# A change to a kernel

A Trainium2 kernel in raw Bass. Each change is traced through the code before it is run; then its result is given, and at the end why.

## The inputs

From the reference program:

~~~python
D_MODEL = 1024
BATCH = 1
SEQ = 512
DEPTH = 2
M_HEADS = 4
M_HEAD_DIM = D_MODEL // 8
M_WIDTH = M_HEADS * M_HEAD_DIM
M_CHUNK = 64
DA_HEADS = 4
DA_HEAD_DIM = D_MODEL // 16
DA_V_DIM = 2 * DA_HEAD_DIM
DA_QK_WIDTH = DA_HEADS * 2 * DA_HEAD_DIM
DA_WIDTH = DA_HEADS * DA_V_DIM
Q_BLOCK = 128
REL_BUCKETS = 32
REL_MAX_DIST = 128
CONV_WIDTH = 3
CONV_DIM = D_MODEL
MOE_GROUPS = 4
EXPERTS_PER_GROUP = 4
N_EXPERTS = MOE_GROUPS * EXPERTS_PER_GROUP
EXPERT_TOP_K = 2
EXPERT_FF = D_MODEL // 2
NORM_EPS = 1e-6
N_EVEN_LAYERS = (DEPTH + 1) // 2
N_ODD_LAYERS = DEPTH // 2
EVEN_SPLITS = [M_WIDTH, M_WIDTH, M_WIDTH, M_WIDTH, M_HEADS, M_HEADS, DA_QK_WIDTH, DA_QK_WIDTH, DA_WIDTH]
EVEN_IN = sum(EVEN_SPLITS)
kernel_name = "hybrid_mlstm_diffattn_shortconv_hmoe"
_drawn_inputs = setup_inputs
def setup_inputs(seed: int = 0) -> dict:
    key = jax.random.key(seed)
    ks = iter(jax.random.split(key, 32))
    nrm = lambda shape, s: jax.random.normal(next(ks), shape, jnp.float32) * s
    D = D_MODEL
    fg_base = jnp.linspace(3.0, 6.0, M_HEADS, dtype=jnp.float32)
    return {
        "x": nrm((BATCH, SEQ, D), 1.0),
        "rel_bias": nrm((REL_BUCKETS, DA_HEADS), 0.5),
        "norm_mix": 1.0 + nrm((DEPTH, D), 0.02),
        "norm_ffn": 1.0 + nrm((DEPTH, D), 0.02),
        "norm_final": 1.0 + nrm((D,), 0.02),
        "w_in_even": nrm((N_EVEN_LAYERS, D, EVEN_IN), D ** -0.5),
        "w_out_even": nrm((N_EVEN_LAYERS, M_WIDTH + DA_WIDTH, D), (M_WIDTH + DA_WIDTH) ** -0.5),
        "m_igate_b": nrm((N_EVEN_LAYERS, M_HEADS), 0.1),
        "m_fgate_b": fg_base[None, :] + nrm((N_EVEN_LAYERS, M_HEADS), 0.1),
        "m_head_norm": 1.0 + nrm((N_EVEN_LAYERS, M_WIDTH), 0.02),
        "lam_q1": nrm((N_EVEN_LAYERS, DA_HEAD_DIM), 0.1),
        "lam_k1": nrm((N_EVEN_LAYERS, DA_HEAD_DIM), 0.1),
        "lam_q2": nrm((N_EVEN_LAYERS, DA_HEAD_DIM), 0.1),
        "lam_k2": nrm((N_EVEN_LAYERS, DA_HEAD_DIM), 0.1),
        "da_subln": 1.0 + nrm((N_EVEN_LAYERS, DA_V_DIM), 0.02),
        "w_in_odd": nrm((N_ODD_LAYERS, D, 3 * CONV_DIM), D ** -0.5),
        "conv_w": nrm((N_ODD_LAYERS, CONV_WIDTH, CONV_DIM), CONV_WIDTH ** -0.5),
        "w_out_odd": nrm((N_ODD_LAYERS, CONV_DIM, D), CONV_DIM ** -0.5),
        "router_group_w": nrm((DEPTH, D, MOE_GROUPS), D ** -0.5),
        "router_group_b": nrm((DEPTH, MOE_GROUPS), 0.01),
        "router_expert_w": nrm((DEPTH, D, N_EXPERTS), D ** -0.5),
        "router_expert_b": nrm((DEPTH, N_EXPERTS), 0.01),
        "exp_w_gate": nrm((DEPTH, N_EXPERTS, D, EXPERT_FF), D ** -0.5),
        "exp_w_up": nrm((DEPTH, N_EXPERTS, D, EXPERT_FF), D ** -0.5),
        "exp_w_down": nrm((DEPTH, N_EXPERTS, EXPERT_FF, D), EXPERT_FF ** -0.5),
    }
def setup_inputs(seed=0):
    import zlib
    import numpy as np
    out = dict(_drawn_inputs(seed))
    spreads = {}
    factors = {'norm_final': 23.765,
     'm_igate_b': 64.0,
     'm_head_norm': 15.016,
     'lam_q1': 6.454,
     'router_group_b': 14.236,
     'router_expert_b': 42.384,
     'lam_q2': 2.754,
     'da_subln': 4.356,
     'norm_ffn': 4.067}
    for name, (base, spread) in spreads.items():
        noise = np.random.default_rng([zlib.crc32(name.encode()), seed]).standard_normal(out[name].shape)
        drawn = base * np.exp(spread * noise) if base else spread * noise
        out[name] = __import__('jax').numpy.asarray(drawn.astype(out[name].dtype))
    for name, factor in factors.items():
        out[name] = (out[name] * factor).astype(out[name].dtype)
    return out
~~~

## The kernel

This version passes the check below. Parts that the changes do not touch are left out, as marked.

~~~python
from contextlib import ExitStack
import numpy as np
import concourse.bass as bass
from concourse import mybir
ALU = mybir.AluOpType
ACT = mybir.ActivationFunctionType
AX = mybir.AxisListType.X
F32 = mybir.dt.float32
F16 = mybir.dt.float16
I32 = mybir.dt.int32
F32R = mybir.dt.float32r
P = 128
D = 1024
T = 512
TT = T // P
KD = D // P
HEADS = 4
# ... lines 18 to 30 left out
PIECE = 4
# ... lines 32 to 34 left out
EVEN_PIECES, ODD_PIECES, EXPERT_PIECES = 9, 8, 3
MOE_BASE = [EVEN_PIECES, EVEN_PIECES + EXPERT_PIECES * E + ODD_PIECES]
ODD_BASE = EVEN_PIECES + EXPERT_PIECES * E
# ... lines 38 to 46 left out
def hybrid_trunk(nc, A, out):
    ctx = ExitStack()
    with ctx:
        def sb(name, shape, dt=F32):
            return ctx.enter_context(nc.sbuf_tensor(name, shape, dt))
        def sem(name):
            return ctx.enter_context(nc.semaphore(name))
        x_sb = sb("x_sb", [P, TT, D])
        hT_flat = sb("hT", [P, 2 * KD * T], F32R)
# ... lines 56 to 72 left out
        subln = sb("subln", [P, 1])
        minus_half = sb("minus_half", [P, TT])
        st = sb("st", [P, 88])
        overflow_flag = sb("overflow_flag", [P, 2], I32)
        def part(lo, *shape):
            n = int(np.prod(shape))
            v = arena[:, lo:lo + n]
            if len(shape) == 1:
                return v
            names = "abcd"[:len(shape)]
            return v.rearrange(f"p ({' '.join(names)}) -> p {' '.join(names)}", **dict(zip(names, shape)))
        hT = hT_flat[:, :].rearrange("p (s k n) -> p s k n", s=2, k=KD)
        xgT = hT_flat[:, 0:4096].rearrange("p (u s k c) -> p u s k c", u=2, s=2, k=KD)
        actT = hT_flat[:, 4096:6144].rearrange("p (u s k c) -> p u s k c", u=2, s=2, k=KF)
        q_cat = part(0, KD, T)
        dkT = part(4096, HEADS, T)
        moT = part(4096, HEADS, T)
        dv = part(6144, TT, T)
        head_row = part(8192, HEADS, P)[0:HEADS]
        neg_m_row = part(8704, T)[0:HEADS, :]
        bias_sb = part(9216, 2, T)
# ... lines 94 to 99 stand in the diff
        aT = xs[:, 2048:3072].rearrange("p (b k) -> p b k", b=2)
        post = xs[:, 3072:4096].rearrange("p (b k) -> p b k", b=2)
# ... lines 102 to 105 left out
        def decay(h, j, lo=0, hi=None):
# ... lines 107 to 123 left out
        sg = part(10240, FF)
        act_h = part(10752, FF)
        y_sb = part(11264, 2, D)
        rt = arena[:, 13312:14352]
        ps = ctx.enter_context(nc.psum_tensor("ps", [P, 8, 512], F32))
        h_dram = nc.dram_tensor("h_rows_dram", (T, D), F32, kind="Internal").ap()
# ... lines 130 to 136 stand in the diff
        first_half_turned, first_half_act, first_half_dve = sem("first_half_turned"), sem("first_half_act"), sem("first_half_dve")
        tr_full = sem("tr_full")
# ... lines 139 to 144 left out
        hi_ready, lo_ready = sem("hi_ready"), sem("lo_ready")
        chunk_done = sem("chunk_done")
        gates_hi, gates_split = sem("gates_hi"), sem("gates_split")
        cat_hi, cat_split = sem("cat_hi"), sem("cat_split")
# ... lines 149 to 153 left out
        job_full, job_act, job_dve = sem("job_full"), sem("job_act"), sem("job_dve")
        lam_sum, lam_exp, subln_ready = sem("lam_sum"), sem("lam_exp"), sem("subln_ready")
        o_unit = sem("o_unit")
        s_full, s_biased, s_max = sem("s_full"), sem("s_biased"), sem("s_max")
        e_ready, a_ready, a_turned, aT_ready = sem("e_ready"), sem("a_ready"), sem("a_turned"), sem("aT_ready")
        o_full, o_square, o_normed = sem("o_full"), sem("o_square"), sem("o_normed")
        on_turned, cat_ready = sem("on_turned"), sem("cat_ready")
# ... lines 161 to 163 left out
        norm_rstd, o_sums, o_rstd = sem("norm_rstd"), sem("o_sums"), sem("o_rstd")
        m_sums, m_rstd = sem("m_sums"), sem("m_rstd")
        m_normed, m_turned, m_cat = sem("m_normed"), sem("m_turned"), sem("m_cat")
        out_full, out_added = sem("out_full"), sem("out_added")
# ... lines 168 to 179 left out
        dve_step, act_step, pool_step = sem("dve_step"), sem("act_step"), sem("pool_step")
# ... lines 181 to 187 left out
        def cols(w, c, n=512):
            return w[:, c:c + n].rearrange("(k p) n -> p k n", p=P)
# ... lines 190 to 231 left out
        def _(sp):
            def load(piece, src, i=None):
                rows = src.shape[1] // 2
                for half in range(2):
                    n = 2 * piece + half
                    if n >= RING:
                        sp.wait_ge(lo_ready, plus(2 * (n - RING) + 2, i, 24))
                    sp.dma_start(ring[:, n % RING, :].rearrange("p (k n) -> p k n", k=rows),
                                 src[:, half * rows:(half + 1) * rows, :]).then_inc(slot_landed[n % RING], 16)
# ... lines 241 to 270 left out
            for t in range(TT):
                sp.dma_start(x_sb[:, t, :], A["x"][0, t * P:(t + 1) * P, :]).then_inc(x_loaded[t], 16)
            for k, c in enumerate(even_cols):
# ... lines 274 to 281 stand in the diff
                    overflow(0)
                    sp.wait_ge(y_back_loaded[TT - 1], 32)
                load(ODD_BASE + k, cols(w_odd, c))
            for half in range(2):
                load(ODD_BASE + 6 + half, cols(A["w_out_odd"][0], half * 512))
# ... lines 287 to 306 left out
        slot_tok = rt[:, 600:616].bitcast(I32)
        back_idx = rt[:, 616:624].bitcast(I32)
# ... lines 309 to 315 stand in the diff
        UNITS = HEADS * TT
# ... lines 317 to 323 stand in the diff
            return j % 2 == 0 or j >= EARLY
        def jobs_before(j, on_act):
            return sum(act_job(i) == on_act for i in range(j))
# ... lines 327 to 332 left out
        def at_start(p):
            return PIECE * p + 6
        def at_last_job(p):
            return PIECE * p + 8
# ... lines 337 to 342 left out
        def step_chunk(l, e):
            return PIECE * (MOE_BASE[l] + (3 * e - 1 if e else 0))
        @block.gpsimd
        def _(pool):
# ... lines 347 to 372 left out
            def rstd(dst, src, n, width, ready):
                g.tensor_scalar(dst, src, 1.0 / width, EPS, ALU.mult, ALU.add).then_inc(pool_step, 1)
# ... lines 375 to 377 left out
            def norm(n):
                for t in range(TT):
                    pool.wait_ge(sumsq_ready, n * TT + t + 1)
                    rstd(st[:, 4 + t:5 + t], st[:, t:t + 1], 1, D, norm_rstd)
# ... lines 382 to 393 left out
            for h in range(HEADS):
                if h + 2 < HEADS:
                    pool.wait_ge(s_biased, TT * (h + 1))
# ... lines 397 to 402 stand in the diff
                pool.wait_ge(m_exp, h + 1)
                for j in range(TT):
                    last = g.affine_select(out=decay(h, j, 0, P), in_=decay(h, j, 0, P), compare_op=ALU.is_ge, fill=0.0, base=0,
# ... lines 406 to 419 stand in the diff
                    pool.wait_ge(h_ready, (2 * l + 1) * TT + t + 1)
                    pool.dma_start(h_dram[t * P:(t + 1) * P, :], h_rows[:, t, :]).then_inc(h_stored, 16)
# ... lines 422 to 443 left out
                with pool.If(pool.value_load(overflow_flag[0:1, l:l + 1], min_val=0, max_val=1) > 0):
                    with pool.Fori(0, E * OVER) as it:
                        pool.wait_ge(o["idx"], it + 1)
                        pool.sem_inc(o["gathers"], 1)
# ... lines 448 to 458 left out
        def _(act):
            s = nc.scalar
            split = [0]
            def splits(upto, i=None):
                for c in range(split[0], min(upto, CHUNKS)):
                    n = c // 2
                    act.wait_ge(slot_landed[n % RING], plus(16 * (n // RING + 1), i, 32))
                    if c >= SPLIT_RING:
                        act.wait_ge(chunk_done, plus(c - SPLIT_RING + 1, i, 24))
                    s.copy(hi_of(c), raw(c)).then_inc(hi_ready, 1)
                    split[0] = c + 1
            def job(j):
# ... lines 471 to 473 left out
                if kind == 0:
                    ins = s.copy(dv[:, i, :], src)
                elif kind == 1:
                    ins = s.copy(q_cat[:, HEADS + i, :], src)
                elif kind == 2:
                    ins = s.copy(dkT[:, i, :], src)
                elif kind == 3:
                    ins = s.copy(q_cat[:, i, :], src)
                elif kind == 4:
                    ins = s.activation(mkT[:, i, :], src, ACT.Copy, scale=float(P) ** -0.5)
                elif kind == 5:
# ... lines 485 to 504 stand in the diff
                        act.wait_ge(x_ready, (n - 1) * TT + t + 1)
                    if n or t:
# ... lines 507 to 515 stand in the diff
                    copy(0)
                    splits(2)
                    copy(1)
                    splits(PIECE)
                    copy(2)
                    splits(at_start(0))
# ... lines 522 to 528 left out
            act.dma_start(gain[:, :], A["norm_mix"][0].partition_broadcast(P)).then_inc(first_gain_loaded, 16)
# ... lines 530 to 540 left out
            s.activation(st[:, 10:12], st[:, 8:10], ACT.Exp).then_inc(lam_exp, 1)
            job(8)
            act.wait_ge(gate_rows_ready, 1)
            s.activation(gate_rows[0:HEADS, 2, :], gate_rows[0:HEADS, 2, :], ACT.Exp, scale=-1.0).then_inc(act_step, 1)
            act.wait_ge(act_step, 1)
            s.activation(gate_rows[0:HEADS, 2, :], gate_rows[0:HEADS, 2, :], ACT.Ln, bias=1.0).then_inc(gate_act, 1)
            job(10)
            act.wait_ge(gate_rows_ready, 2)
            s.activation(gate_rows[0:HEADS, 7, :], gate_rows[0:HEADS, 7, :], ACT.Exp).then_inc(gate_act, 1)
            splits(at_last_job(2))
            splits(at_start(3))
            def soft(u):
                n = (u % TT + 1) * P
                act.wait_ge(s_max, u + 1)
                for m in range(2):
                    c = 2 * (u % 2) + m
                    s.activation(e_maps[:, u % 2, m, 0:n], e_maps[:, u % 2, m, 0:n], ACT.Exp,
                                 bias=st[:, 16 + c:17 + c], accum_out=st[:, 20 + c:21 + c]).then_inc(e_ready, 1)
            def copy_aT(u):
                n = (u % TT + 1) * P
                act.wait_ge(a_turned, u + 1)
                if u >= 2:
                    act.wait_ge(o_unit, u - 1)
                s.copy(aT[:, u % 2, 0:n], ps[:, 4, 0:n]).then_inc(aT_ready, 1)
            def cat(k, l=0):
                s.copy(hT[:, 0, k, :], (yT if l else q_cat)[:, k, :]).then_inc(cat_hi, 1)
            def weights_exp(h):
# ... lines 568 to 623 stand in the diff
                       ps[:, 5, :].rearrange("p (k c) -> p k c", k=4)[:, :, 0:CAP]).then_inc(first_half_act, 1)
                act.wait_ge(xg_turned, E * l + 1)
# ... lines 626 to 631 left out
            def silu(n, gate_done, first=False):
                act.wait_ge(chunk_done, gate_done)
# ... lines 634 to 640 left out
            def copy_y(u, down_done, stored_before):
                act.wait_ge(chunk_done, down_done)
# ... lines 643 to 649 left out
            def experts(l):
# ... lines 651 to 654 left out
                s.activation(g_exp, g_exp, ACT.Exp).then_inc(route_exp, 1)
# ... lines 656 to 692 left out
                with act.If(act.value_load(overflow_flag[0:1, l:l + 1], min_val=0, max_val=1) > 0):
# ... lines 694 to 700 stand in the diff
            splits(at_start(ODD_BASE))
            for p in range(ODD_BASE, ODD_BASE + 6):
                half, kind = divmod(p - ODD_BASE, 3)
                for i in range(4 if kind == 0 else 0):
                    j = half * 12 + i
# ... lines 706 to 715 left out
            for k in range(KD):
                act.wait_ge(odd_y, k + 1)
                cat(k, 1)
            p = ODD_BASE + 6
# ... lines 720 to 726 stand in the diff
        def _(dve):
            v = nc.vector
            done = [0]
            def link(ins):
                done[0] += 1
                ins.then_inc(dve_step, 1)
                dve.wait_ge(dve_step, done[0])
            def bc(ap, axis, *shape):
                return ap.unsqueeze(axis).broadcast_to(list(shape))
            split = [0]
            def splits(upto, i=None):
                for c in range(split[0], min(upto, CHUNKS)):
                    dve.wait_ge(hi_ready, plus(c + 1, i, 24))
                    v.tensor_tensor(lo_of(c), raw(c), hi_of(c).bitcast(F32), ALU.subtract).then_inc(lo_ready, 1)
                    split[0] = c + 1
            def cat(k, n, l=0):
                dve.wait_ge(cat_hi, KD * l + n + 1)
                v.tensor_tensor(hT[:, 1, k, :], (yT if l else q_cat)[:, k, :], hT[:, 0, k, :].bitcast(F32),
                                ALU.subtract).then_inc(cat_split, 1)
            def scaled(n, t):
                if t == 0 and n == 0:
                    dve.wait_ge(first_gain_loaded, 16)
                elif t == 0:
                    dve.wait_ge(gain_loaded, 16 * n)
                dve.wait_ge(norm_rstd, n * TT + t + 1)
                row, h_row, gains = x_sb[:, t, :], h_rows[:, t, :], gain[:, :]
                if n % 2:
                    row, gains = (a.rearrange("q (p k) -> q p k", k=KD) for a in (row, gains))
                    h_row = h_row.rearrange("q (k p) -> q p k", k=KD)
                ins = v.scalar_tensor_tensor(out=h_row, in0=row, scalar=st[:, 4 + t:5 + t],
                                             in1=gains, op0=ALU.mult, op1=ALU.mult)
                ins.then_inc(h_ready, 1)
            def low_part(n, t):
                b, cs = turn_bank(n, t), slice(t * P, (t + 1) * P)
# ... lines 761 to 763 left out
            def norm(n, finish_x=None, ahead=0, copies=True):
                if finish_x and ahead:
                    finish_x(0)
                for t in range(TT):
                    if finish_x and t + ahead < TT:
                        finish_x(t + ahead)
                    scaled(n, t)
                    if copies and t and n:
                        low_part(n, t - 1)
                if n == 0:
                    low_part(n, 0)
                    splits(2)
                    low_part(n, 1)
                    splits(PIECE)
                    low_part(n, 2)
                    splits(at_start(0))
                    low_part(n, 3)
                elif copies:
                    low_part(n, TT - 1)
            def job(j):
                kind, i = j // 4, j % 4
                dst = (dv[:, i, :], q_cat[:, HEADS + i, :], dkT[:, i, :])[kind]
                dve.wait_ge(job_full, j + 1)
                v.tensor_copy(dst, ps[:, job_bank(j), :]).then_inc(job_dve, 1)
# ... lines 788 to 863 left out
            def rows4(ap):
                return ap.rearrange("p (i c) -> p i c", i=TT)
            def weights_arg(h):
                dve.wait_ge(m_row_full, h + 1)
                if h >= 2:
                    dve.wait_ge(mo_full, h - 1)
                elif h == 0:
                    dve.wait_ge(a_turned, UNITS)
                else:
                    dve.wait_ge(o_unit, UNITS)
                for j in range(TT):
                    n = T - j * P
                    last = v.tensor_scalar(decay(h, j), ps[:, 3, j * P:T], a_col[:, j, h:h + 1], 0.0,
                                           ALU.add, ALU.min)
                last.then_inc(m_arg, 1)
# ... lines 879 to 886 left out
            def head_out(h):
# ... lines 888 to 892 left out
                link(v.scalar_tensor_tensor(out=den, in0=o4[:, :, :, P], scalar=-1.0, in1=thr, op0=ALU.mult, op1=ALU.max))
                link(v.tensor_tensor(den, o4[:, :, :, P], den, ALU.max))
                link(v.reciprocal(st[:, 72:76], st[:, 72:76]))
                link(v.tensor_tensor(out4, o4[:, :, :, 0:P], bc(den, 3, P, 2, 2, P), ALU.mult))
                link(v.tensor_reduce(st[:, 76:80], rows4(post[:, 0, :]), AX, ALU.add))
# ... lines 898 to 962 stand in the diff
                gl, el = lg[:, t, 0:GROUPS], lg[:, t, GROUPS:NR]
                cand, score, first = wide[:, t, :], e_score[:, t, :], picks[:, 0, t, :]
                best = [low[:, t, k:k + 1] for k in range(3)]
                link(v.tensor_tensor(lg[:, t, :], ps[:, LOGIT_BANK[t], t * NR:(t + 1) * NR], b_route[:, l, :], ALU.add))
                link(v.tensor_reduce(top_g[:, t:t + 1], gl, AX, ALU.max))
# ... lines 968 to 984 left out
                v.scalar_tensor_tensor(out=member[:, t, :], in0=cand, scalar=best[2], in1=first,
                                       op0=ALU.is_equal, op1=ALU.add).then_inc(picks_ready, 1)
            def route_pair(l):
# ... lines 988 to 990 left out
                cand, score, first = wide[:, pair, :], e_score[:, pair, :], picks[:, 0, pair, :]
# ... lines 992 to 1017 left out
                v.tensor_tensor(member[:, pair, :], cand, first, ALU.add).then_inc(picks_ready, 2)
# ... lines 1019 to 1033 left out
            def select(g, tiles):
                for t in tiles:
                    ins = v.tensor_tensor(sel[:, t, 4 * g:4 * g + 4, 0:CAP], bc(place[:, t, 4 * g:4 * g + 4], 2, P, 4, CAP),
# ... lines 1037 to 1041 left out
            def keep_ranks(l):
                dve.wait_ge(rank_full, (TT + 1) * (l + 1))
# ... lines 1044 to 1057 stand in the diff
                for g in range(2):
                    select(g, (0, 1))
                scaled(n, 3)
# ... lines 1061 to 1066 left out
                v.tensor_tensor(g_exp, lg[:, :, 0:GROUPS], bc(top_g, 2, P, TT, GROUPS), ALU.subtract).then_inc(route_arg, 1)
                v.tensor_tensor(prob[:, 0, :], top_v[:, 1, :], top_v[:, 0, :], ALU.subtract).then_inc(route_arg, 1)
            def combine(l, t):
                dve.wait_ge(y_back_loaded[t], 32 * (l + 1))
                for k in range(2):
                    ins = v.scalar_tensor_tensor(out=x_sb[:, t, :], in0=y_back[:, t, k, :], scalar=top_w[:, t, k:k + 1],
# ... lines 1073 to 1075 left out
                ins.then_inc(x_ready, 1)
# ... lines 1077 to 1247 left out
        def _(pe):
            mm = nc.tensor.matmul
            def turn_h(n, t):
                pe.wait_ge(h_ready, n * TT + t + 1)
                reuse = 2 if n else 3
                if t >= reuse:
                    pe.wait_ge(tr_act, tiles_copied(n, t - reuse, True))
                    pe.wait_ge(tr_dve, tiles_copied(n, t - reuse, False))
                for b in range(2):
                    for k in range(4):
                        c = 4 * b + k
                        last = nc.tensor.transpose(ps[:, turn_bank(n, t) + b, k * P:(k + 1) * P],
                                                   h_rows[:, t, c * P:(c + 1) * P], ident[:, :])
                    last.then_inc(tr_full, 1)
            def norm(n):
                for t in range(TT):
                    turn_h(n, t)
# ... lines 1265 to 1270 left out
            def mm3(out, a, b, start, stop):
                mm(out, a[0], b[0], start=start, stop=False)
                mm(out, a[1], b[0], start=False, stop=False)
                return mm(out, a[0], b[1], start=False, stop=stop)
            def w_rows(c, row, cs=slice(0, 512), width=512):
                return [part_of(c)[:, row * width + cs.start:row * width + cs.stop] for part_of in (hi_of, lo_of)]
            def project(p, i, out, operands, full, order=range(KD), before_k=None):
                for n, k in enumerate(order):
                    c = PIECE * p + k // 2
                    if i == 0:
                        pe.wait_ge(lo_ready, c + 1)
# ... lines 1282 to 1285 left out
                    if i == 3 and k % 2 == 1:
                        last.then_inc(chunk_done, 1)
                if i < 3:
                    last.then_inc(full, 1)
                else:
                    pe.wait_ge(chunk_done, PIECE * (p + 1))
# ... lines 1292 to 1302 stand in the diff
                def operands(k, c):
                    if p in (1, 2, 3, 4, 6):
                        return w_rows(c, k % 2, cs), (hT[:, 0, k, :], hT[:, 1, k, :])
                    return (hT[:, 0, k, cs], hT[:, 1, k, cs]), w_rows(c, k % 2)
                project(p, i, ps[:, job_bank(j), :], operands, job_full)
            def all_jobs(js):
                for j in js:
                    job(j)
# ... lines 1311 to 1319 left out
            for half in range(2):
                mm(ps[0:HEADS, 4 + half, 0:320], rel_w[0:BUCKETS + 1, :],
                   table[0:BUCKETS + 1, half * 320:half * 320 + 320], start=True, stop=True).then_inc(vbias_full, 1)
# ... lines 1323 to 1350 left out
            def turn_a(u):
# ... lines 1352 to 1355 left out
                if u >= 7:
                    pe.wait_ge(cat_ready, heads_turned)
# ... lines 1358 to 1360 left out
            def attend(u):
                h, i = u // TT, u % TT
                pe.wait_ge(aT_ready, u + 1)
                if i == 0 and h:
                    pe.wait_ge(o_normed, h)
# ... lines 1366 to 1368 left out
                last.then_inc(o_unit, 1)
                if i == TT - 1:
                    pe.wait_ge(o_unit, u + 1)
                    pe.sem_inc(o_full, 1)
            def turn_out(h):
                pe.wait_ge(o_normed, h + 1)
                pe.wait_ge(aT_ready, min(UNITS, 4 * h + 7))
                for i in range(TT):
                    last = nc.tensor.transpose(ps[:, 4, i * P:(i + 1) * P], post[:, 1, i * P:(i + 1) * P], ident[:, :])
                last.then_inc(on_turned, 1)
            def weights_row(h):
                if h:
                    pe.wait_ge(m_arg, h)
                else:
                    pe.wait_ge(s_biased, UNITS)
                mm(ps[:, 3, :], head_row[:, h, :], neg_m_row[:, :], start=True, stop=True).then_inc(m_row_full, 1)
            def queries_keys(h):
# ... lines 1386 to 1408 stand in the diff
                pe.wait_ge(m_weighted, h + 1)
                if h:
                    pe.wait_ge(m_centred, h)
                for i in range(TT):
                    for j in range(i + 1):
                        c = (i % 2) * (P + 1)
                        last = mm(ps[:, 5 + i // 2, c:c + P + 1],
# ... lines 1416 to 1427 stand in the diff
                for i in range(TT):
                    last = nc.tensor.transpose(ps[:, 4, i * P:(i + 1) * P], post[:, 0, i * P:(i + 1) * P], ident[:, :])
                last.then_inc(m_turned, 1)
            def project_out(l, base):
# ... lines 1432 to 1438 stand in the diff
                            pe.wait_ge(cat_split, KD * l + m + 1)
                        if midway and m == 2:
                            midway()
                    project(base + half, t, ps[:, half * TT + t, :],
                            lambda k, c: ((hT[:, 0, k, rows], hT[:, 1, k, rows]), w_rows(c, k % 2)), out_full, order, before_k)
# ... lines 1444 to 1459 left out
                def gather_first(t):
# ... lines 1461 to 1464 left out
                    for k in range(KD):
                        ins = mm(ps[:, 5 + k // 4, (k % 4) * P:(k % 4) * P + CAP], h_rows[:, t, k * P:(k + 1) * P], sel_first[:, t, :],
                                  start=False, stop=(t == TT - 1 and k % 4 == 3))
                        if t == TT - 1 and k == 3:
# ... lines 1469 to 1485 stand in the diff
                gather_first(0)
                logits(2)
                turn_h(n, 3)
# ... lines 1489 to 1512 left out
            def gate_or_up(bank, u, c, i, midway=None):
                for k in range(KD):
                    if midway and k == KD // 2:
                        midway()
                    if k % 2 == 0:
                        pe.wait_ge(lo_ready, plus(c + k // 2 + 1, i, 24))
# ... lines 1519 to 1660 left out
~~~

## The check

Each version is built for the chip and then run in the instruction-level simulator with its race detector on. The run must end, and the outputs must be finite and agree with the reference within bounds. A version can fail by a data race, a semaphore race, a deadlock, NaN or inf, wrong values, a read of memory that it has not written, or a refusal by the build. The simulator fills memory that was never written with NaN and refuses most reads of bytes that still belong to an earlier tile. The race detector takes semaphore waits and drains, with what follows from them, as order. Queue order serves between TensorE's matmuls and transposes, except in the row-tile case below; on another engine it does not order a compute instruction's write after an earlier compute instruction's read, whatever the distance. It also counts as data races, when nothing orders them, two engines on one PSUM bank and 32-partition quadrant, reads included; two matmuls from different row tiles of one tiling mode into one bank and quadrant; and two Pool instructions in which different Q7 cores both read or both write the same 16 partitions, the cores being counted from each operand's start partition. A wait on an engine's compute instruction covers its earlier compute instructions. Most reads of SBUF or PSUM bytes last written under another tensor's name are refused, padding included.

## Change 1, to the kernel above

~~~diff
--- before.py
+++ after.py
@@ -94,6 +94,7 @@
         mkT = part(10240, HEADS, T)
         mv = part(12288, TT, HEADS, P + 1)
         gate_rows = part(10240, 8, T)
+        x_rest = [part(lo, 2, D) for lo in (2048, 6144)]
         xs = x_sb[:, :, :].rearrange("p t d -> p (t d)")
         e_maps = xs[:, 0:2048].rearrange("p (b m k) -> p b m k", b=2, m=2)
         a_map = e_maps[:, :, 0, :]
@@ -130,7 +131,8 @@
         y_dram = nc.dram_tensor("y_rows_dram", ((OVER + 1) * E * CAP, D), F32, kind="Internal").ap()
         v_dram = nc.dram_tensor("bias_row_dram", (HEADS, VROW), F32, kind="Internal").ap()
         v_rows_dram = nc.dram_tensor("bias_rows_dram", (HEADS, P, VROW), F32, kind="Internal").ap()
-        x_loaded, x_reloaded = [sem(f"x_loaded{t}") for t in range(TT)], sem("x_reloaded")
+        x_loaded, x_again = [sem(f"x_loaded{t}") for t in range(TT)], [sem("x_again0"), sem("x_again1")]
+        part_full, part_added = sem("part_full"), sem("part_added")
         x_ready = sem("x_ready")
         sumsq_ready, h_ready = sem("sumsq_ready"), sem("h_ready")
         first_sel_ready = sem("first_sel_ready")
@@ -274,8 +276,8 @@
                 if k == RING // 2:
                     load_small(sp)
                 load(k, cols(w_even, c))
-            for half in range(2):
-                load(7 + half, cols(A["w_out_even"][0], half * 512))
+            for first in (512, 0):
+                load(7 if first else 8, A["w_out_even"][0][first:first + 512, :].rearrange("(k p) n -> p k n", p=P))
             load_experts(0)
             for k, c in enumerate(odd_cols):
                 if k == 1:
@@ -309,7 +311,8 @@
         over_place, over_tok = rt[:, 624:628], rt[:, 628:629].bitcast(I32)
         most = rt[:, 629:630]
         rank_sb = rt[:, 632:632 + (TT + 1) * E]
-        EARLY, LATE = 12, 24
+        EARLY, GATES, JOBS = 12, 24, 28
+        PARTS = tuple((t, half) for t in (2, 3, 0, 1) for half in range(2))
         IDX_BANK = (2, 7, 7, 7)
         LOGIT_BANK = (4, 4, 4, 7)
         RANK0 = TT * NR
@@ -317,7 +320,9 @@
         def turn_bank(n, t):
             return 2 * (t % (2 if n else 3))
         def job_bank(j):
-            return 6 + j % 2 if j < LATE else 7
+            return 6 + j % 2
+        def out_bank(t, half):
+            return (0, 1, 2, 3, 5, 6, 7, 3)[2 * t + half]
         def qk_bank(j):
             return (ps[:, 0, :], ps[:, 1, 0:3 * P], ps[:, 2, 0:2 * P], ps[:, 1, 3 * P:T])[j]
         def act_job(j):
@@ -397,6 +402,11 @@
                     load_bias(h + 2)
                 pool.wait_ge(o_sums, h + 1)
                 rstd(st[:, 68:72], st[:, 64:68], TT, P, o_rstd)
+            def load_x_again(i):
+                pool.dma_start(x_rest[i], A["x"][0, 256 * i:256 * i + 256, :].rearrange("(t p) d -> p t d", p=P)
+                               ).then_inc(x_again[i], 16)
+            pool.wait_ge(o_unit, UNITS)
+            load_x_again(1)
             pool.wait_ge(s_biased, UNITS)
             load_gain(1, A["norm_ffn"][0])
             def mask(h):
@@ -406,14 +416,14 @@
                                            pattern=[[1, P]], channel_multiplier=-1)
                 last.then_inc(m_masked, 1)
             mask(0)
+            pool.wait_ge(cat_split, HEADS)
+            load_x_again(0)
             mask(1)
             for h in range(HEADS):
                 pool.wait_ge(m_sums, h + 1)
                 rstd(st[:, 84:88], st[:, 80:84], TT, P, m_rstd)
                 if h + 2 < HEADS:
                     mask(h + 2)
-            pool.wait_ge(m_turned, HEADS)
-            pool.dma_start(x_sb[:, :, :], A["x"][0].rearrange("(t p) d -> p t d", p=P)).then_inc(x_reloaded, 16)
             for l in range(2):
                 norm(2 * l + 1)
                 for t in range(TT):
@@ -485,20 +495,16 @@
                     ins = s.copy(mv[:, i, :, 0:P], src.rearrange("p (h c) -> p h c", h=HEADS))
                 else:
                     s.activation(moT[:, i, :], src, ACT.Exp, scale=-1.0).then_inc(act_step, 1)
-                    act.wait_ge(act_step, 2 * i + 2)
-                    s.activation(moT[:, i, :], moT[:, i, :], ACT.Ln, bias=1.0).then_inc(act_step, 1)
-                    act.wait_ge(act_step, 2 * i + 3)
-                    ins = s.activation(moT[:, i, :], moT[:, i, :], ACT.Exp, scale=-1.0)
+                    act.wait_ge(act_step, i + 2)
+                    ins = s.activation(moT[:, i, :], moT[:, i, :], ACT.Identity, bias=1.0)
                 ins.then_inc(job_act, 1)
-            def norm(n, copies=True, before_last=None, behind_last=None):
+            def norm(n, copies=True, behind_last=None):
                 def copy(t):
                     act.wait_ge(tr_full, 2 * (n * TT + t) + 2)
                     b = turn_bank(n, t)
                     turned = ps[:, b:b + 2, :].rearrange("p b (k c) -> p (b k) c", k=4)
                     s.copy(hT[:, 0, :, t * P:(t + 1) * P] if n % 2 == 0 else hT_route[:, t, :, :], turned).then_inc(tr_act, 1)
                 for t in range(TT):
-                    if t == TT - 1 and before_last:
-                        before_last()
                     if n == 0:
                         act.wait_ge(x_loaded[t], 16)
                     else:
@@ -507,9 +513,9 @@
                         act.wait_ge(sumsq_ready, n * TT + t)
                     s.activation(junk, x_sb[:, t, :], ACT.Square, accum_out=st[:, t:t + 1]).then_inc(sumsq_ready, 1)
                     if copies and t and n and not (behind_last and t == TT - 1):
-                        if n != 2 or t == TT - 1:
+                        if n == 3 or t == TT - 1:
                             copy(t - 1)
-                        elif t == 1:
+                        elif t == n % 2 + 1:
                             copy(0)
                             copy(1)
                 if n == 0:
@@ -568,56 +574,49 @@
                 act.wait_ge(m_arg, h + 1)
                 w = xs[:, 1280 * (h % 2):1280 * (h % 2 + 1)]
                 s.activation(w, w, ACT.Exp).then_inc(m_exp, 1)
-            for step in range(UNITS + 4):
+            def square_out(h):
+                act.wait_ge(o_full, h + 1)
+                if h >= 1:
+                    act.wait_ge(o_normed, h)
+                s.activation(post[:, 0, :], ps[:, 5, :], ACT.Square).then_inc(o_square, 1)
+            def scale_out(h):
+                act.wait_ge(on_turned, h + 1)
+                act.wait_ge(subln_ready, 1)
+                s.activation(q_cat[:, HEADS + h, :], ps[:, 4, :], ACT.Copy, scale=subln[:, 0:1]).then_inc(cat_ready, 1)
+            for step in range(UNITS + 1):
                 if step < UNITS:
                     soft(step)
                     j = EARLY + step
-                    if j < LATE:
-                        if j % 4 == 3:
-                            splits(at_last_job(j // 4))
-                        job(j)
-                        if j % 4 == 3:
-                            splits(at_start(j // 4 + 1))
-                if 1 <= step <= UNITS:
+                    if j % 4 == 3:
+                        splits(at_last_job(j // 4))
+                    job(j)
+                    if j % 4 == 3:
+                        splits(at_start(j // 4 + 1))
+                if step >= 1:
                     copy_aT(step - 1)
                 if step >= 5 and (step - 5) % TT == 0:
-                    h = (step - 5) // TT
-                    act.wait_ge(o_full, h + 1)
-                    if h >= 1:
-                        act.wait_ge(o_normed, h)
-                    s.activation(post[:, 0, :], ps[:, 5, :], ACT.Square).then_inc(o_square, 1)
-                    if h == HEADS - 1:
-                        weights_exp(0)
-                if step == UNITS + 2:
-                    job(LATE)
+                    square_out((step - 5) // TT)
                 if step >= 7 and (step - 7) % TT == 0:
-                    h = (step - 7) // TT
-                    act.wait_ge(on_turned, h + 1)
-                    act.wait_ge(subln_ready, 1)
-                    s.activation(q_cat[:, HEADS + h, :], ps[:, 4, :], ACT.Copy, scale=subln[:, 0:1]).then_inc(cat_ready, 1)
+                    scale_out((step - 7) // TT)
+            act.wait_ge(cat_ready, HEADS - 1)
+            for k in range(HEADS, KD - 1):
+                cat(k)
+            square_out(HEADS - 1)
+            weights_exp(0)
+            scale_out(HEADS - 1)
+            act.wait_ge(cat_ready, HEADS)
+            cat(KD - 1)
             weights_exp(1)
             for h in range(HEADS):
                 act.wait_ge(m_centred, h + 1)
                 s.activation(post[:, 1, :], post[:, 0, :], ACT.Square).then_inc(m_square, 1)
                 if h + 2 < HEADS:
                     weights_exp(h + 2)
-                if h + 2 == HEADS:
-                    splits(at_last_job(6))
-                if h + 1 < HEADS:
-                    job(LATE + h + 1)
-                if h + 2 == HEADS:
-                    act.wait_ge(cat_ready, HEADS)
-                    for k in range(HEADS, KD):
-                        cat(k)
-                    splits(at_start(7))
-                    for k in range(h):
-                        act.wait_ge(m_cat, k + 1)
-                        cat(k)
-            for k in range(HEADS - 2, HEADS):
-                act.wait_ge(m_cat, k + 1)
-                cat(k)
-            splits(at_last_job(7))
-            splits(at_start(8))
+                if h + 1 == HEADS:
+                    splits(PIECE * 9)
+                act.wait_ge(m_cat, h + 1)
+                cat(h)
+            splits(at_last_job(7) + 6)
             def copy_first_xgT(l):
                 act.wait_ge(first_half_turned, l + 1)
                 s.copy(xgT[:, 0, 0, 0:4, 0:CAP],
@@ -694,7 +693,7 @@
                     with act.Fori(0, E * OVER) as it:
                         act.wait_ge(o["done"], it * 3 + 1)
                         s.activation(sg[0:CAP, :], ps[0:CAP, 3, :], ACT.Silu).then_inc(o["silu"], 1)
-            norm(1, before_last=lambda: splits(at_last_job(8)), behind_last=lambda: splits(at_start(9)))
+            norm(1, behind_last=lambda: splits(at_last_job(8)))
             experts(0)
             splits(PIECE * (ODD_BASE + 1))
             norm(2)
@@ -720,7 +719,7 @@
             splits(at_start(p))
             splits(at_last_job(p))
             splits(at_start(p + 1))
-            norm(3, before_last=lambda: splits(at_last_job(p + 1)), behind_last=lambda: splits(at_start(p + 2)))
+            norm(3, behind_last=lambda: splits(at_start(p + 2)))
             experts(1)
             norm(4, copies=False)
         @block.vector
@@ -898,65 +897,85 @@
                 link(v.tensor_scalar(st[:, 76:80], st[:, 76:80], 1.0 / P, None, ALU.mult))
                 v.tensor_tensor(rows4(post[:, 0, :]), rows4(post[:, 0, :]), bc(st[:, 76:80], 2, P, TT, P),
                                 ALU.subtract).then_inc(m_centred, 1)
+            def sigmoid(i):
+                dve.wait_ge(job_act, jobs_before(GATES + i + 1, True))
+                link(v.reciprocal(moT[:, i, :], moT[:, i, :]))
+            def add_part(n):
+                t, half = PARTS[n]
+                dve.wait_ge(x_again[t // 2], 16)
+                dve.wait_ge(part_full, n + 1)
+                xt = x_rest[t // 2][:, t % 2, half * 512:half * 512 + 512]
+                v.tensor_tensor(xt, ps[:, 7, :], xt, ALU.add).then_inc(part_added, 1)
+            def sum_squares(h):
+                dve.wait_ge(o_square, h + 1)
+                v.tensor_reduce(st[:, 64:68], rows4(post[:, 0, :]), AX, ALU.add).then_inc(o_sums, 1)
+            def norm_out(h):
+                dve.wait_ge(o_rstd, h + 1)
+                if h:
+                    dve.wait_ge(on_turned, h)
+                v.tensor_tensor(rows4(post[:, 1, :]), rows4(ps[:, 5, :]), bc(st[:, 68:72], 2, P, TT, P),
+                                ALU.mult).then_inc(o_normed, 1)
             def head_norm_gate(h):
                 dve.wait_ge(m_rstd, h + 1)
                 v.tensor_tensor(rows4(post[:, 0, :]), rows4(post[:, 0, :]), bc(st[:, 84:88], 2, P, TT, P),
                                 ALU.mult).then_inc(m_normed, 1)
-                if h == HEADS - 1:
-                    cat(KD - 1, 3)
-                dve.wait_ge(job_act, jobs_before(LATE + h + 1, True))
+                if h + 1 < HEADS:
+                    add_part(2 * h + 2)
+                else:
+                    splits(PIECE * 9)
                 dve.wait_ge(m_turned, h + 1)
                 v.scalar_tensor_tensor(out=q_cat[:, h, :], in0=ps[:, 4, :], scalar=head_norm[:, h:h + 1],
                                        in1=moT[:, h, :], op0=ALU.mult, op1=ALU.mult).then_inc(m_cat, 1)
-            for step in range(UNITS + 4):
+            for step in range(UNITS + 1):
                 if step < UNITS:
                     biased(step)
-                if 1 <= step <= UNITS:
+                if 1 <= step:
                     combined(step - 1)
                 j = EARLY + step
-                if j < LATE and j % 4 == 3:
+                if j < JOBS and j % 4 == 3:
                     splits(at_last_job(j // 4))
-                if EARLY < j <= LATE and j % 4 == 0:
+                if EARLY < j and j % 4 == 0:
                     splits(at_start(j // 4))
-                if step == UNITS + 1:
-                    weights_arg(0)
+                if j > GATES:
+                    sigmoid(j - GATES - 1)
                 if step >= 5 and (step - 5) % TT == 0:
-                    h = (step - 5) // TT
-                    dve.wait_ge(o_square, h + 1)
-                    v.tensor_reduce(st[:, 64:68], rows4(post[:, 0, :]), AX, ALU.add).then_inc(o_sums, 1)
-                    dve.wait_ge(o_rstd, h + 1)
-                    if h:
-                        dve.wait_ge(on_turned, h)
-                    v.tensor_tensor(rows4(post[:, 1, :]), rows4(ps[:, 5, :]), bc(st[:, 68:72], 2, P, TT, P),
-                                    ALU.mult).then_inc(o_normed, 1)
+                    sum_squares((step - 5) // TT)
+                    norm_out((step - 5) // TT)
+            for n in range(HEADS - 1):
+                cat(HEADS + n, n)
+            sum_squares(HEADS - 1)
+            weights_arg(0)
+            norm_out(HEADS - 1)
+            cat(KD - 1, HEADS - 1)
             weights_arg(1)
             weigh(0)
+            add_part(0)
             for h in range(HEADS):
                 head_out(h)
+                add_part(2 * h + 1)
                 if h + 2 < HEADS:
                     weights_arg(h + 2)
                 dve.wait_ge(m_square, h + 1)
                 v.tensor_reduce(st[:, 80:84], rows4(post[:, 1, :]), AX, ALU.add).then_inc(m_sums, 1)
                 if h + 1 < HEADS:
                     weigh(h + 1)
-                if h + 1 == HEADS:
-                    cat(HEADS + 2, 2)
+                else:
+                    splits(PIECE * 9 - 1)
                 head_norm_gate(h)
-                if h + 2 == HEADS:
-                    splits(at_last_job(6))
-                    for n in range(2):
-                        cat(HEADS + n, n)
-            for n in range(HEADS, KD):
-                cat((HEADS + n) % KD, n)
-            splits(at_start(7))
+                cat(h, HEADS + h)
             def add_output(l, half, t):
-                j, p = half * TT + t, (ODD_BASE + 6 if l else 7) + half
-                if t == TT - 1 and half == 0:
+                j, p = half * TT + t, ODD_BASE + 6 + half
+                if l and t == TT - 1 and half == 0:
                     splits(at_last_job(p))
-                dve.wait_ge(out_full, 8 * l + j + 1)
-                xt = x_sb[:, t, half * 512:half * 512 + 512]
-                v.tensor_tensor(xt, ps[:, j, :], xt, ALU.add).then_inc(x_ready if half else out_added, 1)
-                if t == TT - 1 and half == 0:
+                cs = slice(half * 512, half * 512 + 512)
+                if l == 0:
+                    dve.wait_ge(out_full, 2 * t + half + 1)
+                    total, rest = ps[:, out_bank(t, half), :], x_rest[t // 2][:, t % 2, cs]
+                else:
+                    dve.wait_ge(out_full, 8 + j + 1)
+                    total, rest = ps[:, j, :], x_sb[:, t, cs]
+                v.tensor_tensor(x_sb[:, t, cs], total, rest, ALU.add).then_inc(x_ready if half else out_added, 1)
+                if l and t == TT - 1 and half == 0:
                     splits(at_start(p + 1))
             def route_tile(l, t):
                 dve.wait_ge(logits_full, TT * l + t + 1)
@@ -1044,14 +1063,24 @@
                 v.tensor_copy(rank_sb[:, 0:TT * E], ps[:, 4, RANK0:RANK0 + TT * E])
                 link(v.tensor_reduce(most, ps[:, 7, RANK0:RANK0 + E], AX, ALU.max))
             def mixer_norm(l):
+                n = 2 * l + 1
                 if l == 0:
-                    dve.wait_ge(x_reloaded, 16)
-                n = 2 * l + 1
-                for t in range(TT):
-                    add_output(l, 0, t)
-                for t in range(3):
-                    add_output(l, 1, t)
-                    scaled(n, t)
+                    for t in range(2):
+                        for half in range(2):
+                            add_output(0, half, t)
+                    for t in range(2):
+                        scaled(n, t)
+                    for half in range(2):
+                        add_output(0, half, 2)
+                    splits(step_chunk(l, 0) + 2)
+                    scaled(n, 2)
+                    add_output(0, 0, 3)
+                else:
+                    for t in range(TT):
+                        add_output(l, 0, t)
+                    for t in range(3):
+                        add_output(l, 1, t)
+                        scaled(n, t)
                 route_pair(l)
                 add_output(l, 1, 3)
                 place_pair(l)
@@ -1292,11 +1321,7 @@
                     pe.sem_inc(full, 1)
             def job(j):
                 p, i = j // 4, j % 4
-                if j == LATE:
-                    pe.wait_ge(job_act, jobs_before(LATE, True))
-                elif j > LATE:
-                    pe.wait_ge(job_act, jobs_before(j, True))
-                elif j >= 2:
+                if j >= 2:
                     on_act = act_job(j - 2)
                     pe.wait_ge(job_act if on_act else job_dve, jobs_before(j - 1, on_act))
                 cs = slice(i * P, (i + 1) * P)
@@ -1386,23 +1411,56 @@
                 for j in range(TT):
                     last = mm(qk_bank(j), mkT[:, h, j * P:(j + 1) * P], q_cat[:, h, j * P:T], start=True, stop=True)
                 last.then_inc(m_full, 1)
+            def out_part(n):
+                t, half = PARTS[n]
+                rows = slice(t * P, (t + 1) * P)
+                if n:
+                    pe.wait_ge(part_added, n)
+                for i in range(HEADS):
+                    c = PIECE * 7 + i
+                    if n == 0:
+                        pe.wait_ge(lo_ready, c + 1)
+                        pe.wait_ge(cat_split, i + 1)
+                    last = mm3(ps[:, 7, :], (hT[:, 0, HEADS + i, rows], hT[:, 1, HEADS + i, rows]), w_rows(c, half),
+                               i == 0, i == HEADS - 1)
+                    if n + 1 == len(PARTS):
+                        last.then_inc(chunk_done, 1)
+                if n + 1 < len(PARTS):
+                    last.then_inc(part_full, 1)
+                else:
+                    pe.wait_ge(chunk_done, PIECE * 8)
+                    pe.sem_inc(part_full, 1)
+            def out_tiles(tiles, halves, heads):
+                for k in heads:
+                    c = PIECE * 8 + k
+                    if tiles[0] == 0:
+                        pe.wait_ge(lo_ready, c + 1)
+                        pe.wait_ge(cat_split, HEADS + k + 1)
+                    for t in tiles:
+                        rows = slice(t * P, (t + 1) * P)
+                        for half in halves:
+                            last = mm3(ps[:, out_bank(t, half), :], (hT[:, 0, k, rows], hT[:, 1, k, rows]),
+                                       w_rows(c, half), k == 0, k == HEADS - 1)
+                            if t == TT - 1 and half == 1:
+                                last.then_inc(chunk_done, 1)
+                            elif k == HEADS - 1:
+                                last.then_inc(out_full, 1)
             for step in range(UNITS + 4):
                 if step < UNITS:
                     scores(step)
-                    if EARLY + step < LATE:
-                        all_jobs([EARLY + step])
+                    all_jobs([EARLY + step])
                 if 1 <= step <= UNITS:
                     turn_a(step - 1)
                 if 2 <= step <= UNITS + 1:
                     attend(step - 2)
-                if step == UNITS:
+                if step == UNITS + 1:
                     weights_row(0)
                     queries_keys(0)
-                if step == UNITS + 2:
-                    all_jobs([LATE])
                 if step >= 7 and (step - 7) % TT == 0:
                     turn_out((step - 7) // TT)
             weights_row(1)
+            pe.wait_ge(job_act, jobs_before(JOBS, True))
+            out_part(0)
             pe.wait_ge(o_normed, HEADS)
             pe.wait_ge(cat_ready, HEADS)
             for h in range(HEADS):
@@ -1416,12 +1474,15 @@
                                   decay(h, j, (i - j) * P, (i - j + 1) * P),
                                   mv[:, j, h, :], start=(j == 0), stop=(j == i))
                 last.then_inc(mo_full, 1)
+                out_part(2 * h + 1)
                 if h + 1 < HEADS:
                     queries_keys(h + 1)
                 if h + 2 < HEADS:
                     weights_row(h + 2)
                 if h + 1 < HEADS:
-                    all_jobs([LATE + h + 1])
+                    out_part(2 * h + 2)
+                else:
+                    out_tiles((0, 1), (0, 1), range(HEADS - 1))
                 pe.wait_ge(m_normed, h + 1)
                 if h:
                     pe.wait_ge(m_cat, h)
@@ -1432,7 +1493,7 @@
                 n = 2 * l + 1
                 def tile(half, t, midway=None):
                     first = half == 0 and t == 0
-                    order = (4, 5, 6, 7, 0, 1, 2, 3) if first and l == 0 else range(KD)
+                    order = range(KD)
                     rows = slice(t * P, (t + 1) * P)
                     def before_k(m):
                         if first:
@@ -1469,17 +1530,30 @@
                             ins.then_inc(first_half_turned, 1)
                     if t == TT - 1:
                         ins.then_inc(xg_turned, 1)
-                for t in range(TT):
-                    tile(0, t)
-                tile(1, 0)
-                tile(1, 1)
-                turn_h(n, 0)
-                tile(1, 2)
-                turn_h(n, 1)
                 def first_logits():
                     logits(0)
                     logits(1)
-                tile(1, 3, midway=first_logits)
+                if l == 0:
+                    out_tiles((0, 1), (0, 1), (HEADS - 1,))
+                    for half in range(2):
+                        out_tiles((2,), (half,), range(HEADS))
+                    turn_h(n, 0)
+                    turn_h(n, 1)
+                    pe.wait_ge(part_added, len(PARTS))
+                    out_tiles((3,), (0,), range(HEADS))
+                    first_logits()
+                    out_tiles((3,), (1,), range(HEADS))
+                    pe.wait_ge(chunk_done, PIECE * 9)
+                    pe.sem_inc(out_full, 1)
+                else:
+                    for t in range(TT):
+                        tile(0, t)
+                    tile(1, 0)
+                    tile(1, 1)
+                    turn_h(n, 0)
+                    tile(1, 2)
+                    turn_h(n, 1)
+                    tile(1, 3, midway=first_logits)
                 turn_h(n, 2)
                 ranks(0)
                 ranks(1)
~~~

### Trace

1. Hunks in order.
 - `x_rest` names arena columns 2048..4095 and 6144..8191.
 - `x_reloaded` becomes `x_again[0..1]`. `part_full` and `part_added` are new.
 - SP loads w_out_even by row halves: rows 512..1023 as piece 7, rows 0..511 as piece 8.
 - `LATE` becomes `GATES=24` and `JOBS=28`. `PARTS` and `out_bank` are new, and `job_bank` is always 6 or 7.
 - Pool reloads x in two DMAs.
 - Act: moT jobs write 1+exp(-z). `norm` loses `before_last`. Attention tail, cats and splits move.
 - DVE: reciprocal, `add_part`, moved tail, new `add_output` and `mixer_norm` for l=0.
 - PE: `out_part` in bank 7, `out_tiles`, new l=0 order.

2. x_rest overlays. x_rest[1] covers dv (6144..8191), whose last reader is attend(15). Pool has `wait_ge(o_unit, UNITS)` first. x_rest[0] covers q_cat[4..7]. Their last readers are Act's and DVE's `cat(4..7)`, and Pool waits `cat_split` 4, which follows `cat_hi` 4. Both close.

3. moT shares 4096..6143 with dkT. Do jobs 24..27, now inside the attention loop, overwrite live keys? Job 24+i runs at step 12+i and writes slice i. Scores 12..15 are head 3. Slice 3 is written by job 27, whose `job_full` 28 follows PE's scores(15). Slices 0..2 are dead by then. `act_step` counts: the softplus Exp gives 1, then moT Exp i gives i+2, and the wait is i+2. This closes. DVE `sigmoid(i)` waits `job_act` past job 24+i, then takes the reciprocal, which is sigmoid(z).

4. Tail counts. Steps 5, 9, 13 do heads 0..2 and head 3 follows the loop. PE turn_out(3) is at step 19, inside UNITS+4=20. Cats go 4,5,6,7,0..3 on Act, and DVE uses n=0..7 in the same order. Bank 7: `out_part(0)` follows `job_act` for all 28 jobs, so jobs 26 and 27 have left banks 6 and 7. `part_added` n gates part n.

5. Early cats write hT[:,0,4..6]. Is hT still a projection operand? Act's job(27) has waited `job_full` 28, which PE increments after `chunk_done` 28, so every projection is complete. DVE's low parts follow `cat_hi`. Closed.

6. SPLIT_RING is on a left-out line. The printed lines bound it. The dynamic loop adds 24 chunks per trip with fixed addresses, so it divides 24. A trip of 12 ring slots adds 32 to `slot_landed`, so 12/RING·16=32 and RING=6. A ring slot is 4 rows × 512 fp32 = 8192 bytes, and a chunk is half of it, 4096 bytes, kept as hi and lo. With 12: x_sb 16384 + hT 32768 + arena at least 57408 + ring 49152 + split 98304 = 254016 bytes. The Trainium skill (SBUF page) gives 224 KiB per partition, about 208 usable, so 12 does not fit. The value is at most 8. `at_start(p)=4p+6` after a piece, and `4p+8` during its last job, fit 6 exactly.

7. Release of chunks 28..35. Piece 7 is chunks 28..31. `out_part(7)` alone increments `chunk_done`, taking it from 28 to 32. Piece 8 is chunks 32..35. In `out_tiles` the increment is under `if t == TT - 1 and half == 1`, so `chunk_done` 33..36 comes only from `out_tiles((3,), (1,), range(HEADS))`.

8. Splits in the head loop. At head 3 Act does `splits(36)`. With 6, chunks 34 and 35 need `chunk_done` 29 and 30, from `out_part(7)`. That needs `part_added` 7, from DVE's add_part(6) in head_norm_gate(2), which does not need these splits. DVE's add_part(7) comes before its own splits(35). Chunks 32 to 34 of piece 8 reach lo before `out_tiles` heads 0..2 use them. Closed.

9. The split after the head loop: `splits(at_last_job(7) + 6)`. at_last_job(7) = 4·7+8 = 36, so the target is 42: chunks 36..41. Each waits `act.wait_ge(chunk_done, c - SPLIT_RING + 1)`.
 - With 6: chunk 36 needs 31, 37 needs 32, 38 needs 33, 41 needs 36.
 - With 8: chunk 39 needs 32, 40 needs 33, 41 needs 34.
 At either value Act must see 33 before it leaves this line.

10. Can PE reach 33 without Act? PE order for l=0: head 3 of tiles (0,1), both halves of tile 2, `turn_h(n, 0)`, `turn_h(n, 1)`, `part_added` 8, tile 3 half 0, `first_logits()`, then tile 3 half 1. `turn_h(1, 0)` has `pe.wait_ge(h_ready, n * TT + t + 1)` = 5. h_ready 5 is DVE's `scaled(1, 0)`, after `norm_rstd` 5. Pool gives that after `sumsq_ready` 5. sumsq_ready 5 is Act's Square in `norm(1, ...)`, issued after the split line in Act's program.

11. Could another Act path make that square earlier? The only printed source for n=1 is `norm(1, behind_last=...)`, after `copy_first_xgT` and the other definitions and after the splits call. The replaced code asked `splits(at_start(8))`=38 there, and took chunks up to 40 inside the norm. Now `behind_last` asks for 40, already passed by 42, so it would do nothing. DVE's own request is `splits(step_chunk(0, 0) + 2)` = 38, so nothing on DVE needs Act to be past 38 before the norm.

12. The cycle: Act in splits waits for `chunk_done` 33; PE at turn_h(1,0) waits for `h_ready` 5; DVE waits for `norm_rstd` 5; Pool waits for `sumsq_ready` 5; Act is the one to give it. `chunk_done` stays at 32 on every schedule.

13. Remaining places. In mixer_norm(0), x_rest[0] is read by the adds of t=0,1 before scaled(1,0) and x_rest[1] by t=2,3. h_rows' place is on a left-out line. out_bank(3,1)=3 repeats bank 3 of (1,1): PE reaches it after turn_h(1,1), which follows the adds of tile 1. Bank 7 for (3,0) follows `part_added` 8. These come after or beside the stall, and none is certain to fail before it.

14. Weighing: the overlays and bank moves close on printed waits. The split target of 42 forms a cycle independent of timing, reached before the first norm of the FFN. The forecast is a run that stops with Act, PE, DVE and Pool waiting on each other.

Verdict before the run: it deadlocks (chance of passing: 4 in 100).

### Result

The version deadlocked.

~~~text
DeadlockException: Deadlock detected!
simulate(): machine quiescent with 61 timeline(s) still parked — deadlock:
  core 0 I-1349: parked on SemWait { wait: SyncWait { sync_type: semaphore, id: 132, ant_name: Some("chunk_done"), wait_mode: sem_ge_imm, wait_value: Some(33), wait_reg: None }, receive_overhead_ns: 8 }
  core 0 I-149: parked on SemWait { wait: SyncWait { sync_type: semaphore, id: 131, ant_name: Some("lo_ready"), wait_mode: sem_ge_reg, wait_value: None, wait_reg: Some("SP_tmp_146") }, receive_overhead_ns: 0 }
  core 0 I-3187: parked on SemWait { wait: SyncWait { sync_type: semaphore, id: 176, ant_name: Some("norm_rstd"), wait_mode: sem_ge_imm, wait_value: Some(5), wait_reg: None }, receive_overhead_ns: 7 }
[cut]
~~~

## Trying a fix

Steps 9 to 12 found it: I-1349 is Act's `chunk_done` 33 after the head loop, I-3187 DVE's `norm_rstd` 5; SP's `lo_ready` follows, and the rest is cut. The repair keeps that split within 32 releases and takes the remainder behind `norm(1)`'s last square.

~~~diff
--- before.py
+++ after.py
@@ -617,5 +617,5 @@
                 act.wait_ge(m_cat, h + 1)
                 cat(h)
-            splits(at_last_job(7) + 6)
+            splits(at_start(8))
             def copy_first_xgT(l):
                 act.wait_ge(first_half_turned, l + 1)
@@ -694,5 +694,5 @@
                         act.wait_ge(o["done"], it * 3 + 1)
                         s.activation(sg[0:CAP, :], ps[0:CAP, 3, :], ACT.Silu).then_inc(o["silu"], 1)
-            norm(1, behind_last=lambda: splits(at_last_job(8)))
+            norm(1, behind_last=lambda: splits(at_start(9)))
             experts(0)
             splits(PIECE * (ODD_BASE + 1))
~~~

With a split ring of 6, target 38 needs `chunk_done` 32, which `out_part(7)` gives. DVE also asks for 38. Target 42 needs 36, which precedes `out_full` 8 and so `x_ready` 4 for the last square. Entry to `experts(0)` keeps its old count. Risk remains in left-out lines: where `h_rows` and `hT_route` lie, and the waits before bank 3 is reused. They could hide a race, but the printed order looks sound. Chance of passing: 85 in 100.

The patched version passed the check.

The run confirms the cure in the simulator; the patched version was not run on a chip. `splits(at_start(8))` gives up asking for chunks 38 to 41 before `norm(1, ...)`, an early split that could not complete. The `behind_last` hunk puts that target back from 40 to 42, and the printed lines do not show that it was needed. The ring of 6 and the doubts over `h_rows`, `hT_route` and bank 3 rest on left-out lines.

## Why change 1 failed

The rule is that a wait never passes when an increment that it needs depends on work queued behind that wait. It comes from the code and is confirmed by the message. The replaced kernel also stopped at `splits(at_start(8))` there and took the rest inside the norm, behind the Squares that PE's first turns need. The engines run in parallel and meet only through semaphores (the Trainium skill, architecture page), so a chip would hang too. Not run.

The trace in hindsight. The forecast was right, and by the true cause: steps 7, 9, 10 and 12 decide it and hold. Step 11 is false at "took chunks up to 40 inside the norm": `before_last` asked for 40, but `behind_last` asked for `splits(at_start(9))`, which is 4·9+6 = 42, also inside it. Step 6 rested on a left-out line for SPLIT_RING. Its bound holds; the chunk that parked is 38, with a value of 6. The pass of the patched version leaves no checker failure in the overlays and bank moves of steps 2 to 5 and 13.

To carry over. When a split or prefetch target is raised ahead of other work on the same engine, compute the semaphore count that its last chunk needs and trace whether the increments that supply it depend on work queued behind it.
